# A change to a kernel

A Trainium2 kernel in raw Bass. Each change is traced through the code before it is run; then its result is given, and at the end why.

## The inputs

From the reference program:

~~~python
D_MODEL = 1024
BATCH = 1
SEQ = 512
DEPTH = 2
HEAD_DIM = 64
Q_BLOCK = 128
ROPE_THETA = 10000.0
NORM_EPS = 1e-6
A_HEADS = 8
A_KV_HEADS = 2
IDX_HEADS = 4
IDX_DIM = 64
DSA_TOPK = 256
B_HEADS = 8
B_KV_HEADS = 2
SWA_WINDOW = 128
C_HEADS = 8
C_KV_HEADS = 2
CMP_STRIDE = 16
CMP_LEN = 2 * CMP_STRIDE
CMP_HIDDEN = 128
SLC_BLOCK = 64
SLC_TOPN = 16
NSA_WINDOW = 512
D_HEADS = 8
Q_LORA = 256
KV_LORA = 128
NOPE_DIM = 64
ROPE_DIM = 32
V_DIM = 64
N_EVEN = (DEPTH + 1) // 2
N_ODD = DEPTH // 2
AB_SPLITS = (A_HEADS * HEAD_DIM, A_KV_HEADS * HEAD_DIM, A_KV_HEADS * HEAD_DIM, IDX_HEADS * IDX_DIM, IDX_DIM, IDX_HEADS, A_HEADS * HEAD_DIM, B_HEADS * HEAD_DIM, B_KV_HEADS * HEAD_DIM, B_KV_HEADS * HEAD_DIM, B_HEADS * HEAD_DIM)
AB_COLS = sum(AB_SPLITS)
AB_WIDTH = (A_HEADS + B_HEADS) * HEAD_DIM
CD_SPLITS = (C_HEADS * HEAD_DIM,) + (C_KV_HEADS * HEAD_DIM,) * 6 + (C_HEADS * 3, C_HEADS * HEAD_DIM, Q_LORA, KV_LORA, ROPE_DIM, D_HEADS * V_DIM)
DEPTH_2 = 4
N_MOD = 6
def setup_inputs(seed=0):
    out = dict(first_inputs(seed))
    for name, value in second_inputs(seed + 1).items():
        if name != "x":
            out[name + "_2"] = value
    return out
def setup_inputs(seed=0):
    import zlib
    import numpy as np
    out = dict(_drawn_inputs(seed))
    spreads = {}
    factors = {}
    for name, (base, spread) in spreads.items():
        noise = np.random.default_rng([zlib.crc32(name.encode()), seed]).standard_normal(out[name].shape)
        drawn = base * np.exp(spread * noise) if base else spread * noise
        out[name] = jnp.asarray(drawn.astype(out[name].dtype))
    for name, factor in factors.items():
        out[name] = (out[name] * factor).astype(out[name].dtype)
    return out
~~~

## The kernel

This version passes the check below. Parts that the changes do not touch are left out, as marked.

~~~python
from contextlib import ExitStack
import numpy as np
import concourse.bass as bass
from concourse import mybir
F32 = mybir.dt.float32
BF16 = mybir.dt.bfloat16
ALU = mybir.AluOpType
ACT = mybir.ActivationFunctionType
AX = mybir.AxisListType.X
P = 128
D = 1024
KD = D // P
S = 512
C = 256
ST = S // P
HD = 64
# ... lines 17 to 21 left out
BANK = 512
PROJ_BANKS = 6
TOPK = S // 4
CMP_STRIDE, CMP_LEN, CMP_HID = 16, 32, 128
CMP_HALF = CMP_LEN // 2
NCMP = S // CMP_STRIDE - 1
GRID = 64
ROWS = S // GRID
WIN = 16
TAPS = 31
# ... lines 32 to 34 left out
GW = 256
# ... lines 36 to 52 left out
    out, at = np.zeros((n, n), np.float32), 0
# ... lines 54 to 63 left out
    spread = np.zeros((P, tiles, P), np.float32)
# ... lines 65 to 93 left out
    pairs = np.zeros((P, P), np.float32)
# ... lines 95 to 102 left out
    sel = np.zeros((32, GRID, GRID), np.float32)
    for u in range(2 * WIN - 1):
        sel[u] = inside & (jk - cq + WIN - 1 == u)
    sel[31] = np.where(inside, 0.0, NEG)
# ... lines 107 to 109 left out
    scale = 1.0 / np.sqrt(np.float64(GW * S))
# ... lines 111 to 126 left out
IN_SHAPES = {
    "x": (KD, P, S), "ctx": (KD, P, C), "vectors": (P, NVEC), "sinks": (P, SINKS),
    "ab_in": (D, 2948), "ab_out": (D, D), "cd_in": (D, 2744), "cd_out": (D, D),
    "cmp_w1": (2, CMP_LEN * HD, CMP_HID), "cmp_w2": (2, CMP_HID, HD), "uq": (256, 768), "ukv": (128, 1024),
    "ada_w": (4, D, 6 * D), "mlp_w1": (4, D, FF), "mlp_w2": (4, FF, D), "at_qkv": (D, 1536), "at_o": (D, D),
    "na_qkv": (D, 3 * D), "na_rpb": (32, 16 * 15), "na_o": (D, D), "pw1": (D, 2 * D), "pw2": (D, D), "ft_w": (D, D),
}
class Tile:
    def __init__(self, pairs, out, taker, op, dst, arg=None, tile=None):
        self.tile = tile
        self.pairs, self.out, self.taker, self.op, self.dst, self.arg = pairs, out, taker, op, dst, arg
def build_program(nc, dram, out_dram, stages_kept=10000):
    ctx = ExitStack()
    with ctx:
        def sb(name, shape, dt=F32):
            return ctx.enter_context(nc.sbuf_tensor(name, shape, dt))
        def sem(name):
            return ctx.enter_context(nc.semaphore(name))
        ARENA = 24960
        X = sb("X", [P, KD, S])
        H = sb("H", [P, KD, S])
# ... lines 148 to 150 left out
        arena = sb("arena", [P, ARENA + 2 * BANK])
        partial = arena[:, ARENA:ARENA + 2 * BANK].rearrange("p (v n) -> p v n", v=2)
        ident = sb("ident", [P, P])
        identb = sb("identb", [P, P], BF16)
        half_select = sb("half_select", [P, 2, P], BF16)
        mean_d = sb("mean_d", [P, P])
# ... lines 157 to 165 left out
        sd = sb("sd", [P, S])
        rstd = sb("rstd", [P, S])
        eps = sb("eps", [P, 1])[:, :]
        q_diagonal = sd[:, :].rearrange("p (b n) -> p b n", b=Q_BUFS)
        psum = ctx.enter_context(nc.psum_tensor("psum", [P, 8 * BANK], F32))
        def bank(b, n=BANK, at=0):
            return psum[:, b * BANK + at:b * BANK + at + n]
# ... lines 173 to 176 left out
        def reserve(n, at=None):
            if at is not None:
                top[0] = at
            a = arena[:, top[0]:top[0] + n]
            top[0] += n
            assert top[0] <= ARENA, top[0]
            return a
        stage_of = {e: sem(f"{e}_stage") for e in ("pe", "act", "dve", "pool")}
        act_steps, dve_steps, pool_steps = sem("act_steps"), sem("dve_steps"), sem("pool_steps")
        inputs_in, tables_in = sem("inputs_in"), sem("tables_in")
        weights_in = [sem(f"weights_in{i}") for i in range(RING)]
        tile_ready, act_took, dve_took = sem("tile_ready"), sem("act_took"), sem("dve_took")
        ada_summed, ada_ready, ada_taken = sem("ada_summed"), sem("ada_ready"), sem("ada_taken")
        squares_ready, mean_ready, sd_ready = sem("squares_ready"), sem("mean_ready"), sem("sd_ready")
        square_read, scaled_ready, norm_ready = sem("square_read"), sem("scaled_ready"), sem("norm_ready")
        centred, sumsq_ready = sem("centred"), sem("sumsq_ready")
        spread_ready, yn_ready, swap_ready = sem("spread_ready"), sem("yn_ready"), sem("swap_ready")
        cos_ready, rope_done = sem("cos_ready"), sem("rope_done")
        scores_ready, negmax_ready, probs_ready = sem("scores_ready"), sem("negmax_ready"), sem("probs_ready")
        exp_done, turned = sem("exp_done"), sem("turned")
        copied = sem("copied")
        o_ready, o_taken = sem("o_ready"), sem("o_taken")
        pv_done = sem("pv_done")
        bias_in, bias_used = [sem("bias_in0"), sem("bias_in1")], sem("bias_used")
# ... lines 201 to 206 stand in the diff
        stages, blocks = [], []
        def block(view, upper=None):
            shape = view.shape
# ... lines 210 to 222 left out
        def next_ada():
            if not ada_left:
                return None
            layer, j = ada_left.pop(0)
            b = block(dram["ada_w"][layer, :, 512 * j:512 * j + 512].rearrange("(k p) n -> p k n", p=P))
            return b, layer, j
        def stage(kind, **kw):
            kw["kind"] = kind
            kw.setdefault("loads", [])
            stages.append(kw)
            return kw
        def wide(src, tiles_of, k=KD, cols=512, width=None, **kw):
            total = width or src.shape[1]
            groups_ = []
            for c0 in range(0, total, cols):
                c1 = min(total, c0 + cols)
                b = block(src[:, c0:c1].rearrange("(k p) n -> p k n", p=P))
                groups_.append([b, (c0, c1)])
                a = next_ada()
                groups_[-1].append(a)
            st = stage("project", groups=[], **kw)
            for b, (c0, c1), a in groups_:
                st["groups"].append((b, tiles_of(b, c0, c1), a))
            return st
        def t_tile(b, k, col, width, act, n, taker, op, dst, arg=None, part=0, tile=None):
# ... lines 248 to 250 left out
        def n_tile(b, k, col, width, act, tt, taker, op, dst, arg=None):
# ... lines 252 to 254 left out
        def norm(src, dst, n, gain, shift=None, sq=None):
# ... lines 256 to 261 left out
        WORK = 7680
        work = reserve(6144)
# ... lines 264 to 287 left out
        def headnorm(tiles, n, consts, rows, parts, swap=None, cos=None, sin=None, wk=None):
# ... lines 289 to 291 left out
        headnorm([(QA[:, t], V("qa_g")) for t in range(4)] + [(KA[:, 0], V("ka_g")), (KI[:, 0], V("ki_g"))]
                 + [(QB[:, t], V("qb_g")) for t in range(4)] + [(KB[:, 0], V("kb_g"))]
                 + [(QI[:, t], None) for t in range(2)],
                 S, pair_constants, PAIR_ROWS, P, swap_t, cos_t, sin_t, work)
        stage("dsa", wk=work)
        def causal(qt):
# ... lines 298 to 305 stand in the diff
                        units=2 * n // P, gate=gate, sink=sink, clamp=clamp, bias=bias, krows=krows, split=split)
        passes = []
        for t in range(4):
            passes.append(attn_pass(
# ... lines 310 to 323 left out
        work = reserve(6144)
# ... lines 325 to 331 left out
        GH = reserve(2 * ST * 12).rearrange("p (e t n) -> p e t n", e=2, t=ST)
# ... lines 333 to 380 left out
        passes = []
# ... lines 382 to 420 left out
        passes = []
# ... lines 422 to 426 left out
        attention(passes, work, 512)
        wide(dram["cd_out"], lambda b, c0, c1: residual_tiles(b, c0, c1, X, H, S, None))
        while ada_left:
            stage("project", groups=[(None, [], next_ada())])
        def mod(layer, chunk, v):
# ... lines 432 to 438 stand in the diff
            start_ada(layer + 1) if layer < 3 else None
            top[0] = 0
            hid = reserve(32 * S).rearrange("p (t s) -> p t s", s=S)
            hidc = reserve(32 * C).rearrange("p (t s) -> p t s", s=C) if with_ctx else None
            def up(b, c0, c1):
                out = []
                out += [t_tile(b, KD, P * j, P, H, S, "act", "relu2", hid[:, c0 // P + j]) for j in range(4)]
# ... lines 446 to 459 stand in the diff
        prep(0, True)
        norm(X, H, S, sg(0, 0), mod(0, 0, 0), sq=low_arena)
        norm(CX, CH, C, sg(0, 1), mod(0, 0, 1))
        top[0] = 0
        work = reserve(WORK)
        rope_t = reserve(2 * S + P)
        hn_t = reserve(PAIR_TILES * (PAIR_ROWS + P))
        Q = reserve(8 * S).rearrange("p (t s) -> p t s", s=S)
# ... lines 468 to 473 stand in the diff
                out += [t_tile(b, KD, P * j, P, H, S, "act", "copy", Q[:, c0 // P + j]) for j in range(4)]
                out += [t_tile(b, KD, P * j, P, CH, C, "act", "copy", QX[:, c0 // P + j]) for j in range(4)]
                return out
# ... lines 477 to 491 left out
        passes = []
# ... lines 493 to 498 left out
        for t in range(8):
            passes.append(attn_pass(
                lambda g, q0, q1, t=t: QX[:, t, q0:q1],
# ... lines 502 to 515 stand in the diff
        top[0] = 0
        work = reserve(7680)
# ... lines 518 to 526 stand in the diff
                if c0 < 1024:
                    out.append(t_tile(b, KD, P * j, P, H, S, "act", "scale", QN[:, c0 // P + j], 0.125))
                elif c0 < 2048:
                    kt = c0 // P - 8 + j
                    out.append(t_tile(b, KD, P * j, P, H, S, "act", "copy", KN[:, kt, 0:S]))
# ... lines 532 to 539 left out
        passes = []
# ... lines 541 to 550 left out
        norm(X, H, S, sg(0, 0), mod(2, 0, 0), sq=H)
# ... lines 552 to 556 left out
        work = reserve(4096)
# ... lines 558 to 563 left out
        stage("conv", U=U, CV=CV, sig=SIG, taps=work[:, 0:TAPS * P].rearrange("p (t n) -> p t n", t=TAPS))
        stage("layernorm", src=CV, dst=H, sq=SIG)
        wide(dram["pw2"], lambda b, c0, c1: [
# ... lines 567 to 582 stand in the diff
        tl = []
        for g in range(4):
            for d2 in range(2):
                prs = []
                for tt in range(ST):
                    prs.append((FA[:, tt, g, d2 * P:d2 * P + P], dq[:, tt, 0:S]))
                    prs.append((FA[:, tt, g, GW + d2 * P:GW + d2 * P + P], dq[:, tt, S:2 * S]))
# ... lines 590 to 604 left out
        for s_, st in enumerate(stages):
# ... lines 606 to 613 left out
                for b, tiles, a in st["groups"]:
# ... lines 615 to 652 left out
            elif st["kind"] == "latnorm":
                n_squares += 3
        assert used == list(range(len(used))), used[:60]
        tables_before = []
# ... lines 657 to 663 stand in the diff
            st["sd0"], st["pe0"] = sd_count, misc_count
            sd_count += dict(norm=1, headnorm=2, latnorm=1, layernorm=1).get(st["kind"], 0)
            misc_count += dict(compress=7, rpb=16, layernorm=1).get(st["kind"], 0)
        def gate(eng, own, s):
# ... lines 668 to 672 left out
            if tables_before[s]:
                eng.wait_ge(tables_in, tables_before[s])
# ... lines 675 to 702 left out
        def attn_buffers(st):
            km = st["keys_max"]
            nb = 4 if km <= BANK else 2
            probs = [st["wk"][:, i * km:(i + 1) * km] for i in range(nb)]
            return probs, st["wk"][:, nb * km:nb * km + km // P * 4 * CHUNK].rearrange(
# ... lines 708 to 714 stand in the diff
                return None, HD * j, HD * j + HD
            return j % 2, P * (j // 2), P * (j // 2) + P
        def unit_keys(p, j):
# ... lines 718 to 721 left out
        def _(pe):
# ... lines 723 to 726 left out
            n = dict(block=0, ada=0, norm=0, sq=0, mean=0, spread=0, swap=0, unit=0, pair=0, pas=0, idx=0, down=0,
                     yn=0, rope=0, sumsq=0, misc=0, split=0)
            def weights(b):
                pe.wait_ge(weights_in[b % RING], landed[b])
            def modulation(a):
                layer, j = a[1], a[2]
                pe.wait_ge(ada_summed, n["ada"] + 1)
# ... lines 734 to 736 left out
                for v in range(vs):
                    for m in range(4):
                        last = nc.tensor.matmul(bank(7)[:, 2 * m + v:2 * m + v + 1], partial[:, v, P * m:P * m + P],
                                                ones[:, :], start=(v == 0 and m == 0), stop=(v == vs - 1 and m == 3),
                                                skip_group_check=True)
                last.then_inc(ada_ready, 1)
# ... lines 743 to 748 left out
            def project(st):
                waited = 0
                for b, tiles, a in st["groups"]:
                    if b is not None:
                        weights(b)
                    for t in tiles:
                        part, rows, cols = t.out
                        at = tiles_made[0] % PROJ_BANKS
                        if at in bank_freed:
                            pe.wait_ge(*bank_freed[at])
                        out = psum[part:part + rows, at * BANK:at * BANK + cols]
                        for k, (lhs, rhs) in enumerate(t.pairs):
                            if st["chases"] and waited < k + 1:
                                waited = k + 1
                                pe.wait_ge(norm_ready, st["norm_x"] + waited)
                            if st["chases"] and cols == C and waited <= KD and st["norm_c"] is not None:
                                waited = KD + 1
                                pe.wait_ge(norm_ready, st["norm_c"] + KD)
                            last = nc.tensor.matmul(out, lhs, rhs, start=(k == 0), stop=(k == len(t.pairs) - 1))
                        last.then_inc(tile_ready, 1)
                        tiles_made[0] += 1
                        taken[t.taker] += 1
                        bank_freed[at] = (act_took if t.taker == "act" else dve_took, taken[t.taker])
                    ride(a)
            def down(st):
                hid, hidc = st["hid"], st["hidc"]
                for half, kb, b, a in st["groups"]:
                    weights(b)
                    w = slot(b, KD)
                    for m in range(4):
# ... lines 779 to 782 left out
                        for k in range(KD):
                            if half == 0 and m == 0:
                                kt = KD * kb + k
                                pe.wait_ge(act_took, st["hid_done"][kt if hidc is None else 8 * (kt // 4) + 4 + kt % 4])
                            last = nc.tensor.matmul(bank(m), w[:, k, P * m:P * m + P], hid[:, KD * kb + k, :],
                                                    start=(kb == 0 and k == 0), stop=(kb == 3 and k == KD - 1))
                        if hidc is not None:
                            for k in range(KD):
                                last = nc.tensor.matmul(bank(4 + m // 2, C, C * (m % 2)), w[:, k, P * m:P * m + P],
                                                        hidc[:, KD * kb + k, :], start=(kb == 0 and k == 0 and m % 2 == 0),
                                                        stop=(kb == 3 and k == KD - 1), skip_group_check=True)
                        if kb == 3 or m == 3:
                            last.then_inc(tile_ready, 1)
                            tiles_made[0] += 1
                        if kb == 3:
                            taken["dve"] += 1
                            bank_freed[m] = bank_freed[4 + m // 2] = (dve_took, taken["dve"])
                    ride(a)
# ... lines 801 to 811 stand in the diff
                    pe.wait_ge(squares_ready, n["sq"] + k + 1)
                    last = nc.tensor.matmul(bank(6, st["n"]), mean_d[:, :], st["dst"][:, k, 0:st["n"]],
                                            start=(k == 0), stop=(k == KD - 1))
                last.then_inc(mean_ready, 1)
                n["sq"] += KD
            def headnorm(st):
                N, parts, rows = st["n"], st["parts"], st["rows"]
                normed = [t for t in st["tiles"] if t[1] is not None]
                sqb = st["wk"][:, 0:2 * S].rearrange("p (b s) -> p b s", b=2)
                for i in range(len(normed)):
                    pe.wait_ge(squares_ready, n["sq"] + i + 1)
                    last = nc.tensor.matmul(bank(0, N)[0:rows], st["consts"](i)[0], sqb[0:parts, i % 2, 0:N],
                                            start=(i == 0), stop=(i == len(normed) - 1))
                    last.then_inc(square_read, 1)
# ... lines 826 to 840 left out
                    n["rope"] += len(st["tiles"])
# ... lines 842 to 854 left out
                nc.tensor.matmul(bank(3 + i % 2, N)[0:parts], st["swap"], src, start=True,
                                 stop=True).then_inc(swap_ready, 1)
# ... lines 857 to 936 left out
                        nc.tensor.matmul(bank(n["idx"] % 2, nk), QI[lo:lo + 64, h // 2, qt * P:qt * P + P],
                                         KI[lo:lo + 64, 0, 0:nk], start=True, stop=True).then_inc(idx_ready, 1)
                        n["idx"] += 1
            def compress(st):
                wk = st["wk"]
                F = wk[:, 0:4 * CMP_HALF * NCMP].rearrange("p (v l n) -> p v l n", v=2, l=CMP_HALF)
# ... lines 943 to 955 left out
                for v in range(2):
# ... lines 957 to 960 left out
                    for g in range(2):
# ... lines 962 to 964 left out
                        else:
                            last = nc.tensor.matmul(psum[0:NCMP, 3 * BANK + 64 * g:3 * BANK + 64 * g + 64],
                                                    hid[:, v, g, :], w2, start=(g == 0), stop=True, skip_group_check=True)
                    last.then_inc(misc_pe, 1)
                for half in range(2):
                    for g in range(2):
                        last = nc.tensor.matmul(bank(6)[HD * g:HD * g + HD, half * 12 * ST:(half + 1) * 12 * ST],
                                                ident[:, HD * half:HD * half + HD], GC[:, :, 12 * g:12 * g + 12],
                                                start=(half == 0), stop=True, skip_group_check=True)
                last.then_inc(misc_pe, 1)
                n["misc"] += 7
            def latnorm(st):
                sqb = st["wk"][:, 0:3 * S].rearrange("p (b s) -> p b s", b=3)
                for i in range(3):
                    pe.wait_ge(squares_ready, n["sq"] + i + 1)
                    last = nc.tensor.matmul(bank(0 if i < 2 else 1), mean_d[:, :], sqb[:, i, :], start=(i != 1),
                                            stop=(i != 0))
                last.then_inc(mean_ready, 1)
                n["sq"] += 3
# ... lines 984 to 990 stand in the diff
                        n["misc"] += 1
            def conv(st):
                for c in range(CONV_PE):
# ... lines 994 to 999 left out
            def layernorm(st):
                for k in range(KD):
                    last = nc.tensor.matmul(bank(0), mean_d[:, :], st["src"][:, k, :], start=(k == 0), stop=(k == KD - 1))
                last.then_inc(misc_pe, 1)
                n["misc"] += 1
                for k in range(KD):
                    pe.wait_ge(squares_ready, n["sq"] + k + 1)
                    last = nc.tensor.matmul(bank(1), mean_d[:, :], st["sq"][:, k, :], start=(k == 0), stop=(k == KD - 1))
                last.then_inc(mean_ready, 1)
                n["sq"] += KD
            work_of = dict(project=project, down=down, norm=norm_sum, headnorm=headnorm, attention=attention, dsa=dsa,
                           compress=compress, latnorm=latnorm, rpb=rpb, conv=conv, layernorm=layernorm)
            for s, st in enumerate(stages):
                if s == 0 or not (st["kind"] in ("norm", "down", "prep", "conv") or st.get("chases")):
# ... lines 1014 to 1021 stand in the diff
                pe.sem_inc(stage_of["pe"], 1)
        @nc_block.scalar
        def _(act):
            steps = [0]
            n = dict(tile=0, sq=0, mean=0, unit=0, read=0, scaled=0, idx=0, misc_pe=0, misc_act=0, norm=0, pv=0, normed=0)
            def step(ins):
                ins.then_inc(act_steps, 1)
                steps[0] += 1
            def settle():
# ... lines 1031 to 1036 stand in the diff
                    for t in tiles:
                        n["tile"] += 1
                        if t.taker != "act":
                            continue
                        act.wait_ge(tile_ready, n["tile"])
                        part, rows, cols = t.out
                        at = (n["tile"] - 1) % PROJ_BANKS * BANK
# ... lines 1044 to 1046 left out
                        elif t.op == "scale":
                            nc.scalar.activation(t.dst, src, ACT.Copy, scale=t.arg).then_inc(act_took, 1)
# ... lines 1049 to 1052 left out
                        elif t.op == "plus":
                            nc.scalar.activation(t.dst, src, ACT.Identity, bias=t.arg).then_inc(act_took, 1)
                        elif t.op == "sigmoidb":
                            nc.scalar.activation(t.dst, src, ACT.Sigmoid, bias=t.arg).then_inc(act_took, 1)
# ... lines 1057 to 1061 left out
                for dst, src in st.get("extra", []):
                    step(nc.scalar.activation(dst, src, ACT.Copy))
                if n["read"]:
                    act.wait_ge(act_took, n["read"])
            def down(st):
                n["tile"] += 14
# ... lines 1068 to 1080 stand in the diff
                        act.wait_ge(scaled_ready, n["scaled"] + k + 1)
                        nc.scalar.activation(st["dst"][:, k, 0:N], st["dst"][:, k, 0:N], ACT.Identity,
                                             bias=st["shift"](k)).then_inc(norm_ready, 1)
                    act.wait_ge(norm_ready, n["normed"])
                    n["scaled"] += KD
            def headnorm(st):
                N, parts, rows = st["n"], st["parts"], st["rows"]
                normed = [t for t in st["tiles"] if t[1] is not None]
                sqb = st["wk"][:, 0:2 * S].rearrange("p (b s) -> p b s", b=2)
                for i, (data, g) in enumerate(normed):
                    if i >= 2:
                        act.wait_ge(square_read, n["sq"] + i - 1)
                    nc.scalar.activation(sqb[0:parts, i % 2, 0:N], data, ACT.Square).then_inc(squares_ready, 1)
                n["sq"] += len(normed)
                act.wait_ge(square_read, n["sq"])
                nc.scalar.activation(st["wk"][0:rows, 2 * S:2 * S + N], bank(0, N)[0:rows], ACT.Sqrt,
                                     bias=eps[0:rows]).then_inc(sd_ready, 1)
            def attention(st):
                units = units_of(st)
                probs, turned_b = attn_buffers(st)
                d = depths(st)
                base, pv0 = n["unit"], n["pv"]
                def copy_turned(u):
                    pi, j = units[u]
                    p = st["passes"][pi]
                    a, b, nk = unit_keys(p, j)
                    rows, chunk = min(P, p["krows"]), u // 4
                    act.wait_ge(turned, base + u + 1)
                    if chunk >= 2:
                        act.wait_ge(pv_done, pv0 + chunk - 1)
                    t0 = (4 + (u % d["nt"])) * BANK
                    g, q0, q1 = unit_rows(p, j)
                    q0, q1 = q0 % CHUNK, (q1 - 1) % CHUNK + 1
                    if p["split"]:
                        src = psum[0:rows, t0:t0 + (b - a) * P].rearrange("p (t g s) -> p t g s", g=2, s=HD)
                        dst = turned_b[0:rows, chunk % 2, a:b, :, q0:q1]
                    else:
                        src = psum[0:rows, t0:t0 + (b - a) * P].rearrange("p (t s) -> p t s", s=P)
                        dst = turned_b[0:rows, chunk % 2, a:b, g, q0:q1]
                    nc.scalar.activation(dst, src, ACT.Copy).then_inc(copied, 1)
                U, lag = len(units), d["turn"]
                for u in range(U + lag):
                    if u < U:
                        pi, j = units[u]
                        p = st["passes"][pi]
                        a, b, nk = unit_keys(p, j)
                        act.wait_ge(negmax_ready, base + u + 1)
                        if u >= d["nb"]:
                            act.wait_ge(turned, base + u - d["nb"] + 1)
                        c = (base + u) % 8
                        if p["sink"] is not None:
                            step(nc.scalar.activation(small[:, 32 + c:33 + c], p["sink"], ACT.Exp, bias=small[:, c:c + 1]))
                        s0 = (u % d["nb"]) * d["wide"]
                        nc.scalar.activation(probs[u % d["nb"]][:, 0:nk], psum[:, s0:s0 + nk], ACT.Exp,
                                             bias=small[:, c:c + 1], accum_out=small[:, 8 + c:9 + c]).then_inc(exp_done, 1)
                    if u >= lag:
                        copy_turned(u - lag)
                n["unit"] += U
                n["pv"] += U // 4
                act.wait_ge(copied, n["unit"])
# ... lines 1141 to 1151 left out
            def compress(st):
# ... lines 1153 to 1158 left out
                nc.scalar.activation(KCT[:, 0:NCMP], bank(2, NCMP), ACT.Copy).then_inc(misc_act, 1)
                act.wait_ge(misc_pe, 6)
                nc.scalar.activation(VCN[0:NCMP, :], bank(3, P)[0:NCMP], ACT.Copy).then_inc(misc_act, 1)
# ... lines 1162 to 1165 left out
            def latnorm(st):
# ... lines 1167 to 1171 left out
                act.wait_ge(mean_ready, n["norm"])
                step(nc.scalar.activation(st["wk"][:, 3 * S:4 * S], bank(0), ACT.Sqrt, bias=eps, scale=float(D // 256)))
                nc.scalar.activation(st["wk"][:, 4 * S:5 * S], bank(1), ACT.Sqrt, bias=eps,
                                     scale=float(D // 128)).then_inc(sd_ready, 1)
            def rpb(st):
# ... lines 1177 to 1192 stand in the diff
                    for tap in range(TAPS):
                        if c >= 1:
                            act.wait_ge(taps_used, (c - 1) * TAPS + tap + 1)
                        nc.scalar.activation(st["taps"][:, tap, :], ident[:, :], ACT.Copy,
                                             scale=V("cv_w")[:, k * TAPS + tap:k * TAPS + tap + 1]).then_inc(taps_ready, 1)
# ... lines 1198 to 1201 left out
            def layernorm(st):
                for k in range(KD):
                    act.wait_ge(centred, k + 1)
                    nc.scalar.activation(st["sq"][:, k, :], st["src"][:, k, :], ACT.Square).then_inc(squares_ready, 1)
                n["norm"] += 1
                act.wait_ge(mean_ready, n["norm"])
                nc.scalar.activation(sd[:, :], bank(1), ACT.Sqrt, bias=eps).then_inc(sd_ready, 1)
                for k in range(KD):
                    act.wait_ge(scaled_ready, n["scaled"] + k + 1)
                    nc.scalar.activation(st["dst"][:, k, :], st["dst"][:, k, :], ACT.Silu, bias=V("cv_lnb")[:, k:k + 1],
                                         scale=V("cv_lng")[:, k:k + 1]).then_inc(norm_ready, 1)
                n["scaled"] += KD
                n["normed"] += KD
                act.wait_ge(norm_ready, n["normed"])
# ... lines 1216 to 1225 left out
            step(nc.scalar.activation(diagm[:, :], arena[:, 0:P], ACT.Copy))
            step(nc.scalar.activation(prevm[:, :], arena[:, P:2 * P], ACT.Copy))
            settle()
            act.sem_inc(inputs_in, 32)
# ... lines 1230 to 1238 stand in the diff
                if f:
                    f(st)
                settle()
                act.sem_inc(stage_of["act"], 1)
# ... lines 1243 to 1249 stand in the diff
            def settle():
                dve.wait_ge(dve_steps, steps[0])
            def chain(ins):
                step(ins)
                settle()
            pending = []
            def ride(a):
                if pending:
                    layer, j = pending.pop()[1:]
                    vs = ada_vectors(layer, j)
                    dve.wait_ge(ada_ready, n["ada"] + 1)
                    bias = V(f"ada_b{layer}")[:, 4 * j:4 * j + 4].unsqueeze(2).to_broadcast([P, 4, vs])
# ... lines 1262 to 1265 left out
                if a:
                    b, layer, j = a
# ... lines 1268 to 1271 left out
                    for k in range(KD):
                        for v in range(vs):
# ... lines 1274 to 1276 left out
                            else:
                                dve.wait_ge(dve_steps, steps[0] - vs + 1)
                                ins = nc.vector.scalar_tensor_tensor(partial[:, v, :], w[:, k, :], cond[:, k, v:v + 1],
# ... lines 1280 to 1290 left out
                for b, tiles, a in st["groups"]:
# ... lines 1292 to 1318 left out
            def down(st):
                for half, kb, b, a in st["groups"]:
                    if kb < 3:
                        n["tile"] += 1
                    else:
                        for m in range(4):
# ... lines 1325 to 1328 left out
                            ins = nc.vector.scalar_tensor_tensor(X[:, o, :], bank(m), st["gate"](o), X[:, o, :], ALU.mult,
                                                                 ALU.add)
                            if st["hidc"] is not None and m % 2:
                                for c in (m - 1, m):
                                    step(ins)
                                    ins = nc.vector.scalar_tensor_tensor(
# ... lines 1335 to 1338 left out
                dve.wait_ge(dve_took, n["took"])
                if n["ada"]:
                    dve.wait_ge(ada_taken, n["ada"])
# ... lines 1342 to 1351 stand in the diff
                    dve.wait_ge(norm_ready, st["norm0"] + KD)
                else:
                    n["scaled"] += KD
                    dve.wait_ge(scaled_ready, n["scaled"])
            def headnorm(st):
                N, parts, rows, wk = st["n"], st["parts"], st["rows"], st["wk"]
# ... lines 1358 to 1360 left out
                dve.wait_ge(sd_ready, n["sd"] + 1)
                nc.vector.reciprocal(wk[0:rows, 3 * S:3 * S + N], wk[0:rows, 2 * S:2 * S + N]).then_inc(sd_ready, 1)
                n["sd"] += 2
                T = len(st["tiles"])
                rope = st["swap"] is not None
                def scale(i):
# ... lines 1367 to 1369 left out
                    dve.wait_ge(spread_ready, n["spread"] + 1)
# ... lines 1371 to 1414 left out
                        chain(nc.vector.tensor_tensor(psum[:, s0:s0 + S], psum[:, s0:s0 + S], p["bias"](j), ALU.add))
# ... lines 1416 to 1442 left out
                        nc.vector.tensor_scalar(pb, pb, by, p["gate"](j), ALU.mult, ALU.mult).then_inc(probs_ready, 1)
# ... lines 1444 to 1453 left out
                        nc.vector.tensor_tensor(p["dst"][:, 0:N], src, p["z"][:, 0:N], ALU.mult).then_inc(o_taken, 1)
                    else:
                        nc.vector.tensor_copy(p["dst"][:, 0:N], src).then_inc(o_taken, 1)
# ... lines 1457 to 1472 left out
            def dsa(st):
# ... lines 1474 to 1476 left out
                for qt in range(1, ST):
                    nk = (qt + 1) * P
                    for h in range(4):
# ... lines 1480 to 1484 left out
                        else:
                            ins = nc.vector.scalar_tensor_tensor(acc[h % 2][:, 0:nk], wk[:, i * S:i * S + nk], w,
# ... lines 1487 to 1496 left out
            def compress(st):
                wk = st["wk"]
                F = wk[:, 0:4 * CMP_HALF * NCMP].rearrange("p (v l g n) -> p v l g n", v=2, l=CMP_HALF, g=2)
                step(nc.vector.tensor_copy(cmpmb[:, :, 0:NCMP], cmpm[:, :, :]))
                for v, (own, pe_) in enumerate(((KC, "pe_k"), (VC, "pe_v"))):
                    dve.wait_ge(misc_pe, v + 1)
                    for g in range(2):
                        for half in range(2):
# ... lines 1505 to 1510 left out
                            ins = nc.vector.tensor_tensor(F[lo:lo + HD, v, :, g, :], win, add, ALU.add)
# ... lines 1512 to 1556 left out
                    nc.vector.tensor_tensor(st["dst"][:, k, :], st["src"][:, k, :], rstd[:, :],
                                            ALU.mult).then_inc(scaled_ready, 1)
# ... lines 1559 to 1599 left out
                        ins = nc.gpsimd.tensor_tensor(st["sq"][:, 0, 0:N], st["sq"][:, 0, 0:N], st["sq"][:, k, 0:N],
                                                      ALU.add)
# ... lines 1602 to 1628 left out
                        nc.gpsimd.tensor_tensor(t1b[:, i % 2, 0:N], src, st["cos"][0:parts, 0:N],
                                                ALU.mult).then_inc(cos_ready, 1)
                        n["swap"] += 1
                    if st["swap"] is not None:
                        n["rope"] += len(st["tiles"])
# ... lines 1634 to 1689 left out
    rpb = np.ones((32, 16 * 15), np.float32)
# ... lines 1691 to 1727 left out
    dram = {n: nc.dram_tensor(f"in_{n}", a.shape, mybir.dt.from_np(a.dtype), kind="ExternalInput").ap()
            for n, a in arrays.items()}
# ... lines 1730 to 1733 left out
~~~

## The check

Each version is built for the chip and then run in the instruction-level simulator with its race detector on. The run must end, and the outputs must be finite and agree with the reference within bounds. A version can fail by a data race, a semaphore race, a deadlock, NaN or inf, wrong values, a read of memory that it has not written, or a refusal by the build. The simulator fills memory that was never written with NaN and refuses most reads of bytes that still belong to an earlier tile.

## Change 1, to the kernel above

~~~diff
--- before.py
+++ after.py
@@ -201,6 +201,7 @@
         idx_ready, relu_ready, idx_taken = sem("idx_ready"), sem("relu_ready"), sem("idx_taken")
         scratch_in, out_done = sem("scratch_in"), sem("out_done")
         q_ready = sem("q_ready")
+        rstd_diagonal, rstd_ready = sem("rstd_diagonal"), sem("rstd_ready")
         glu_done, taps_ready, taps_used = sem("glu_done"), sem("taps_ready"), sem("taps_used")
         misc_pe, misc_act, misc_dve = sem("misc_pe"), sem("misc_act"), sem("misc_dve")
         rpb_table = nc.dram_tensor("rpb_table", (16, GRID, 15, GRID), F32).ap()
@@ -298,8 +299,8 @@
             return 0, qt + 1
         def causal_pv():
             return [(kt, kt * P, S) for kt in range(ST)]
-        def attention(passes, wk, keys_max):
-            stage("attention", passes=passes, wk=wk, keys_max=keys_max)
+        def attention(passes, wk, keys_max, loads=()):
+            stage("attention", passes=passes, wk=wk, keys_max=keys_max, loads=list(loads))
         def attn_pass(q, k, v, keys, pv, dst=None, z=None, masks=None, first=True, last=True, n=S, gate=None, sink=None,
                       clamp=False, bias=None, krows=P, split=True):
             return dict(q=q, k=k, v=v, keys=keys, pv=pv, dst=dst, z=z, masks=masks, first=first, last=last, n=n,
@@ -432,7 +433,7 @@
             return lambda k: mods[:, layer % 2, chunk * KD + k, v:v + 1]
         def sg(half, v):
             return lambda k: sgain[:, half, v, k:k + 1]
-        def mlp(layer, with_ctx):
+        def mlp(layer, with_ctx, loads=(), after_tables=False):
             norm(X, H, S, sg(1, 0), mod(layer, 3, 0), sq=low_arena)
             if with_ctx:
                 norm(CX, CH, C, sg(1, 1), mod(layer, 3, 1))
@@ -446,14 +447,15 @@
                 if with_ctx:
                     out += [t_tile(b, KD, P * j, P, CH, C, "act", "relu2", hidc[:, c0 // P + j]) for j in range(4)]
                 return out
-            wide(dram["mlp_w1"][layer], up)
+            wide(dram["mlp_w1"][layer], up, after_tables=after_tables)
             groups = []
             for half in range(2):
                 for kb in range(4):
                     b = block(dram["mlp_w2"][layer, 1024 * kb:1024 * kb + 1024, 512 * half:512 * half + 512]
                               .rearrange("(k p) n -> p k n", p=P))
                     groups.append((half, kb, b, next_ada()))
-            stage("down", groups=groups, hid=hid, hidc=hidc, gate=mod(layer, 5, 0), gatec=mod(layer, 5, 1))
+            stage("down", groups=groups, hid=hid, hidc=hidc, gate=mod(layer, 5, 0), gatec=mod(layer, 5, 1),
+                  loads=list(loads))
         def prep(layer, with_ctx):
             stage("prep", layer=layer, needs=[(0, 0), (1, 0)] + ([(0, 1)] if with_ctx else [])
                   + ([(1, 1)] if layer == 0 else []))
@@ -468,6 +470,7 @@
         QX = reserve(8 * C).rearrange("p (t s) -> p t s", s=C)
         K2 = reserve(2 * (S + C)).rearrange("p (t s) -> p t s", s=S + C)
         V2 = reserve(6 * 256).rearrange("p (t n) -> p t n", t=6)
+        na_sel, na_rpb = reserve(GRID * GRID), reserve(16 * 15)
         def at_tiles(b, c0, c1):
             out = []
             if c0 < 1024:
@@ -502,14 +505,16 @@
                 lambda g, k0, k1, t=t: K2[:, t // 4, S + k0:S + k1],
                 lambda g, kt, t=t: V2[:, 4 + kt, HD * (2 * (t // 4) + g):HD * (2 * (t // 4) + g) + HD],
                 lambda qt: (0, 2), [(kt, 0, C) for kt in range(2)], CH[:, t], n=C))
-        attention(passes, work, 768)
+        attention(passes, work, 768, [(na_sel[0:32], dram["na_select"]), (na_rpb[0:32], dram["na_rpb"])])
+        stage("rpb", sel=na_sel, rpb=na_rpb,
+              tab=arena[:, KD * S:KD * S + 2 * GRID * GRID].rearrange("p (m n) -> p m n", m=2))
         def at_out(b, c0, c1):
             out = []
             out += residual_tiles(b, c0, c1, X, H, S, mod(0, 2, 0))
             out += residual_tiles(b, c0, c1, CX, CH, C, mod(0, 2, 1))
             return out
         wide(dram["at_o"], at_out)
-        mlp(0, True)
+        mlp(0, True, after_tables=True)
         prep(1, True)
         norm(X, H, S, sg(0, 0), mod(1, 0, 0), sq=H)
         norm(CX, CH, C, sg(0, 1), mod(1, 0, 1))
@@ -518,9 +523,6 @@
         QN = reserve(8 * S).rearrange("p (t s) -> p t s", s=S)
         KN = reserve(8 * (S + C)).rearrange("p (t s) -> p t s", s=S + C)
         VN = reserve(6 * 1024).rearrange("p (t n) -> p t n", t=6)
-        na_sel, na_rpb = KN.rearrange("p t s -> p (t s)")[:, 0:4096], VN.rearrange("p t s -> p (t s)")[:, 0:240]
-        na_tab = QN.rearrange("p t s -> p (t s)")
-        stage("rpb", sel=na_sel, rpb=na_rpb, tab=na_tab, load_first=True)
         def na_tiles(b, c0, c1):
             out = []
             for j in range(4):
@@ -567,16 +569,15 @@
             t_tile(b, KD, P * j, P, H, S, "dve", "residb", X[:, c0 // P + j],
                    (V("cv_b2")[:, c0 // P + j:c0 // P + j + 1], mod(2, 2, 0)(c0 // P + j), SIG[:, j % 2]), tile=c0 // P + j)
             for j in range(4)])
-        mlp(2, False)
+        dg = reserve(2 * 512, at=32 * S).rearrange("p (k n) -> p k n", k=2)
+        dq = reserve(ST * 2 * S).rearrange("p (k n) -> p k n", k=ST)
+        mlp(2, False, loads=[(dg, dram["dft_group"].rearrange("(k p) n -> p k n", p=P)),
+                             (dq, dram["dft_seq"].rearrange("(k p) n -> p k n", p=P))])
         prep(3, False)
         norm(X, H, S, sg(0, 0), mod(3, 0, 0), sq=H)
         top[0] = 0
         FA = reserve(ST * 4 * 512).rearrange("p (t g n) -> p t g n", t=ST, g=4)
-        dg = reserve(2 * 512).rearrange("p (k n) -> p k n", k=2)
-        dq = reserve(ST * 2 * S).rearrange("p (k n) -> p k n", k=ST)
         tmpf = reserve(2 * S).rearrange("p (t s) -> p t s", s=S)
-        stage("idle", loads=[(dg, dram["dft_group"].rearrange("(k p) n -> p k n", p=P)),
-                             (dq, dram["dft_seq"].rearrange("(k p) n -> p k n", p=P))])
         tl = [Tile([(H[:, 2 * g + k, tt * P:tt * P + P], dg[:, k, :]) for k in range(2)], (0, P, 512), "act", "copy",
                    FA[:, tt, g, :]) for g in range(4) for tt in range(ST)]
         stage("project", groups=[(None, tl, None)])
@@ -657,7 +658,7 @@
         n_tab = 0
         for st in stages:
             tables_before.append(n_tab)
-            n_tab += 16 * (2 if st["kind"] == "rpb" else len(st["loads"]))
+            n_tab += 16 * len(st["loads"])
         N_INPUTS = 11
         sd_count = misc_count = 0
         for st in stages:
@@ -708,7 +709,7 @@
                 "p (c t g s) -> p c t g s", c=2, g=2, s=CHUNK)
         def depths(st):
             if st["keys_max"] <= BANK:
-                return dict(nb=4, wide=BANK, nt=2, scale=2, turn=3)
+                return dict(nb=4, wide=BANK, nt=2, scale=1, turn=3)
             return dict(nb=2, wide=2 * BANK, nt=1, scale=1, turn=2)
         def unit_rows(p, j):
             if p["split"]:
@@ -801,11 +802,16 @@
             def norm_sum(st):
                 if st["sd0"]:
                     pe.wait_ge(sd_ready, st["sd0"])
+                    pe.wait_ge(norm_ready, st["norm0"])
                 if st["sq"] is not None:
                     pe.wait_ge(sumsq_ready, n["sumsq"] + 1)
-                    nc.tensor.matmul(bank(6, st["n"]), mean_d[:, :], st["sq"][:, 0, 0:st["n"]], start=True,
-                                     stop=True).then_inc(mean_ready, 1)
+                    for i in range(ST):
+                        last = nc.tensor.matmul(bank(6)[:, i:i + 1], st["sq"][:, 0, P * i:P * i + P], mean_d[:, 0:1],
+                                                start=(i == 0), stop=(i == ST - 1), skip_group_check=True)
+                    last.then_inc(mean_ready, 1)
                     n["sumsq"] += 1
+                    pe.wait_ge(rstd_diagonal, n["sumsq"])
+                    nc.tensor.matmul(bank(6), mean_d[:, :], rstd[:, :], start=True, stop=True).then_inc(rstd_ready, 1)
                     n["sq"] += KD
                     return
                 for k in range(KD):
@@ -984,7 +990,7 @@
             def rpb(st):
                 for m in range(2):
                     for c in range(8):
-                        if n["idx"] >= 0 and m * 8 + c >= 2:
+                        if m * 8 + c >= 2:
                             pe.wait_ge(misc_act, 4 + m * 8 + c - 1)
                         nc.tensor.matmul(bank(c % 2)[0:120], st["rpb"][0:32, 120 * m:120 * m + 120],
                                          st["sel"][0:32, 512 * c:512 * c + 512], start=True, stop=True).then_inc(misc_pe, 1)
@@ -1014,8 +1020,6 @@
                     gate(pe, "pe", s)
                 elif tables_before[s] > tables_before[s - 1]:
                     pe.wait_ge(tables_in, tables_before[s])
-                if st["kind"] == "rpb":
-                    pe.wait_ge(tables_in, tables_before[s] + 32)
                 f = work_of.get(st["kind"])
                 if f:
                     f(st)
@@ -1031,6 +1035,8 @@
                 if steps[0]:
                     act.wait_ge(act_steps, steps[0])
             def project(st):
+                if st.get("after_tables"):
+                    act.wait_ge(scratch_in, 16 * 16)
                 if st.get("pads") is not None:
                     pads = st["pads"]
                 for b, tiles, a in st["groups"]:
@@ -1068,13 +1074,16 @@
             def norm(st):
                 N = st["n"]
                 into = st["dst"] if st["sq"] is None else st["sq"]
+                if st["sq"] is not None:
+                    step(nc.scalar.activation(sd[:, 8:9], eps, ACT.Sqrt))
                 for k in range(KD):
                     if st["sq"] is not None:
                         act.wait_ge(dve_took, st["x_done"][k])
                     nc.scalar.activation(into[:, k, 0:N], st["src"][:, k, 0:N], ACT.Square).then_inc(squares_ready, 1)
                 n["norm"] += 1
                 act.wait_ge(mean_ready, n["norm"])
-                nc.scalar.activation(sd[:, 0:N], bank(6, N), ACT.Sqrt, bias=eps).then_inc(sd_ready, 1)
+                cols = N if st["sq"] is None else ST
+                nc.scalar.activation(sd[:, 0:cols], bank(6, cols), ACT.Sqrt, bias=eps).then_inc(sd_ready, 1)
                 n["normed"] += KD
                 if st["shift"] is not None:
                     for k in range(KD):
@@ -1177,16 +1186,13 @@
                 for m in range(2):
                     for c in range(8):
                         act.wait_ge(misc_pe, st["pe0"] + m * 8 + c + 1)
-                        if m == 1 and c == 0:
-                            act.wait_ge(scratch_in, 128)
-                        nc.scalar.activation(st["tab"][0:120, 512 * c:512 * c + 512], bank(c % 2)[0:120],
+                        nc.scalar.activation(st["tab"][0:120, m, 512 * c:512 * c + 512], bank(c % 2)[0:120],
                                              ACT.Copy).then_inc(misc_act, 1)
                     act.wait_ge(misc_act, 4 + 8 * (m + 1))
                     for h in range(8):
                         act.dma_start(rpb_table[8 * m + h].rearrange("c r j -> r c j"),
-                                      st["tab"][15 * h:15 * h + 15, :].rearrange("p (c j) -> p c j", c=GRID)
+                                      st["tab"][15 * h:15 * h + 15, m, :].rearrange("p (c j) -> p c j", c=GRID)
                                       ).then_inc(scratch_in, 16)
-                act.wait_ge(scratch_in, 256)
             def conv(st):
                 for c in range(CONV_PE):
                     k = KD - CONV_PE + c
@@ -1230,9 +1236,6 @@
             for s, st in enumerate(stages):
                 if s == 0 or not (st["kind"] in ("prep", "conv") or (st["kind"] == "norm" and st["sq"] is not None)):
                     gate(act, "act", s)
-                if st["kind"] == "rpb":
-                    act.dma_start(st["sel"][0:32, :], dram["na_select"]).then_inc(tables_in, 16)
-                    act.dma_start(st["rpb"][0:32, :], dram["na_rpb"]).then_inc(tables_in, 16)
                 for dst, src in st["loads"]:
                     act.dma_start(dst, src).then_inc(tables_in, 16)
                 f = work_of.get(st["kind"])
@@ -1243,7 +1246,7 @@
         @nc_block.vector
         def _(dve):
             steps = [0]
-            n = dict(tile=0, took=0, ada=0, unit=0, pair=0, spread=0, swap=0, cos=0, sd=0, idx=0, scaled=0, rope=0, yn=0, pv=0)
+            n = dict(tile=0, took=0, ada=0, unit=0, pair=0, spread=0, swap=0, cos=0, sd=0, idx=0, scaled=0, rope=0, yn=0, pv=0, diag=0)
             def step(ins):
                 ins.then_inc(dve_steps, 1)
                 steps[0] += 1
@@ -1342,10 +1345,21 @@
             def norm(st):
                 N = st["n"]
                 dve.wait_ge(sd_ready, n["sd"] + 1)
-                chain(nc.vector.reciprocal(rstd[:, 0:N], sd[:, 0:N]))
+                if st["sq"] is None:
+                    chain(nc.vector.reciprocal(rstd[:, 0:N], sd[:, 0:N]))
+                    by = rstd[:, 0:N]
+                else:
+                    chain(nc.vector.reciprocal(sd[:, ST:2 * ST], sd[:, 0:ST]))
+                    nc.vector.scalar_tensor_tensor(
+                        rstd[:, :].rearrange("p (t q) -> p t q", t=ST), ident[:, :].unsqueeze(1).to_broadcast([P, ST, P]),
+                        float(D), sd[:, ST:2 * ST].unsqueeze(2).to_broadcast([P, ST, P]), ALU.mult,
+                        ALU.mult).then_inc(rstd_diagonal, 1)
+                    n["diag"] += 1
+                    dve.wait_ge(rstd_ready, n["diag"])
+                    by = bank(6)
                 for k in range(KD):
                     nc.vector.scalar_tensor_tensor(st["dst"][:, k, 0:N], st["src"][:, k, 0:N], st["gain"](k),
-                                                   rstd[:, 0:N], ALU.mult, ALU.mult
+                                                   by, ALU.mult, ALU.mult
                                                    ).then_inc(norm_ready if st["shift"] is None else scaled_ready, 1)
                 n["sd"] += 1
                 if st["shift"] is None:
~~~

### Trace

1. Hunks in order.
- New semaphores `rstd_diagonal`, `rstd_ready`.
- `attention(...)` and `mlp(...)` take `loads`; `mlp` also takes `after_tables`.
- `na_sel`, `na_rpb` get 4096 + 240 arena columns beside Q..V2. The `rpb` stage moves behind the layer-0 attention, with `tab` at arena columns 4096..12288.
- The old `rpb` stage leaves the gap between the layer-1 norms and the `na` project.
- `dg`, `dq` move to columns 16384.. and load in the layer-2 `down`. The `idle` stage goes.
- `n_tab` counts only `loads`. `depths` changes scale from 2 to 1.
- Norm with `sq`: per-token mean in bank 6 columns 0..3, diagonal in `rstd`, broadcast matmul back to bank 6, DVE reads bank 6.
- `rpb` on ACT: no scratch waits; the wait moves to the `after_tables` project.

2. Norm arithmetic. The matmul `st["sq"][:, 0, P * i:P * i + P]` against `mean_d[:, 0:1]` gives [128, 1], the mean of squares of tokens 128i..128i+127, in column i. `start=(i == 0)` clears the bank's bits, and columns 1 to 3 then overwrite, as the Trainium skill's PSUM page states for clear bits. ACT takes Sqrt of 4 columns; DVE puts reciprocals in `sd[:, 4:8]`. The diagonal holds D/sd, and `mean_d` holds 1/D (latnorm's `scale=float(D // 256)` agrees), so the product is 1/sd of token q on every partition. Values agree.

3. Is bank 6 or `rstd` reused too early? The broadcast matmul follows `pe.wait_ge(rstd_diagonal, n["sumsq"])`, which follows the reciprocal, which follows `sd_ready` from ACT's bank 6 read. DVE then waits `rstd_ready`, at 1 for the first such norm and 2 for the second. The next norm's PE write waits `norm_ready` at `norm0`, so all eight DVE reads precede it, directly or through ACT's shift. The next write of `rstd` is on DVE after `rstd_ready`, so PE has finished reading it. DVE has one PSUM input beside an SBUF one, which is legal. Project uses banks 0 to 5 and ride uses 7. This part is ordered.

4. The table warm-up `nc.scalar.activation(sd[:, 8:9], eps, ACT.Sqrt)` writes column 8, which DVE's `sd[:, 0:8]` traffic does not touch; ACT's later Sqrt covers columns 0..3. Earlier attention reads of `sd` through `q_diagonal` lie behind gated projects. Who fills `eps` is in omitted lines. ACT's prior order comes from the gate at stage 0.

5. `rpb` placement. The columns total 7680 + 1152 + 4096 + 2048 + 1536 + 1536 + 4336 = 22384, leaving 2576 for `hn_t`, whose constants are left out. The loads go out on ACT after its attention gate, and PE's gate at `rpb` waits `tables_before`, which includes both. `tab` overlaps `work` and Q, but the attention is a finished stage by then. The table DMAs still read columns 4096..12288 during `at_out` and the norms. `low_arena` is presumably columns 0..4096, though its definition is left out. The first arena write there is `hid`, all by ACT, behind `act.wait_ge(scratch_in, 16 * 16)`: 16 DMAs of 16 make 256. Copies of c wait `misc_pe`; PE waits `misc_act` at 4 + i - 1 for i from 2 to 15, so bank i % 2 is free. That closes.

6. `depths` scale 1: presumably DVE scales unit u-1 after the row maximum of u. ACT's exp of u-1 needs `turned` of u-5 at most, which depends on earlier probabilities only. No cycle appears in the printed half; the wide case already runs with scale 1 and a smaller turn.

7. `dg` occupies 16384..17408 and `dq` 17408..21504. Layer 2 has no `hidc`, so `hid` ends at 16384. ACT's `down` gate precedes the DMAs. FA is 0..8192 and `tmpf` 8192..9216, so neither touches them. At `prep(3)` PE takes the `elif tables_before[s] > tables_before[s - 1]` wait, so tables are in before use.

8. Which stages now follow a norm directly? First, the `na` project: it followed `rpb`, now it follows the CX norm. Its H tiles have eight pairs with k as the H chunk, so the first tile waits `norm_x + 1` to `norm_x + 8`. Context tiles of width C wait `norm_c + KD`; whether a K context tile precedes the V ones is in omitted lines. Nothing visible breaks.

9. Second, the Fourier project, `stage("project", groups=[(None, tl, None)])`. It followed `idle` and now follows `norm(X, H, S, sg(0, 0), mod(3, 0, 0), sq=H)`. PE skips its gate for a stage with `st.get("chases")`. Does such a stage wait for all of H? The wait is `if st["chases"] and waited < k + 1`, where k counts pairs inside one tile. These tiles have two pairs, `H[:, 2 * g + k, ...]` for k in 0, 1. Tile 0 (g=0) waits `norm_x + 1`, then `norm_x + 2`, and `waited` stays 2. Tiles 1 to 3 read H[0], H[1]. Tile 4 (g=1, tt=0) reads H[2], H[3] with no further wait.

10. Could something else order tile 4? Its bank is `at` = 4 plus the earlier count modulo 6, and `bank_freed` for the first six tiles names takers of earlier stages. Only tile 6 on waits for an ACT copy from this stage, and ACT makes that after its `act.wait_ge(norm_ready, n["normed"])`. So tiles 4 and 5 read H[2] and H[3] with nothing behind ACT's shift write `nc.scalar.activation(st["dst"][:, k, 0:N], ...)` of chunks 2 and 3. The removed `idle` stage had separated the norm from this project.

11. The assignment of `chases` is left out. Printed lines show that it exists for every project and that gates are skipped by it. If it goes by the preceding stage being a norm, the race is certain; if it excludes weightless groups, PE gates and the access is safe. No printed line closes this.

12. Weighing: the new norm, the moved `rpb` and the moved tables close on printed lines. The riskiest access is PE's read of H[2] and H[3] in the Fourier project, now directly behind a norm, with a chase wait that covers two chunks. The forecast is a data race on H, held with moderate confidence because the setting of `chases` is unseen.

Verdict before the run: it fails with a data race (chance of passing: 45 in 100).

### Result

The version failed with a data race.

~~~text
RaceCondition: Single-core race (core 0)
READ(H) without proper synchronization with prior op WRITE(H) which is Activation instruction #1557, but this READ is only synchronized with Activation instructions through #1556.
Prior Instruction I-14640 : ACT Activation wait:S[scaled_ready]>=83 out=[dt.float32@H_set+1024:[[4096, 128], [1, 512]]] in=[dt.float32@H_set+1024:[[4096, 128], [1, 512]], dt.float32@mods_set+100:[[192, 128], [1, 1]], 1, 0] func=ActivationFunctionType.Identity  update:S[norm_ready]++1
Current Instruction I-9881 :  PE Matmult wait:S[dve_took]>=80 out=[dt.float32@psum_set+2560:[[4096, 128], [1, 512]]] in=[dt.float32@arena_set+16384:[[25984, 128], [1, 512]], dt.float32@H_set+1024:[[4096, 128], [1, 128]]] start_tensor_calc=True stop_tensor_calc=False tile_size=(128, 128) tile_position=(0, 0) 
~~~

## Trying a fix

Steps 9 and 10 found this fault. The PE read at `H` +1024 is chunk 2, with `dg` at arena column 16384 and bank 5 (psum +2560): tile 4's first pair. It is ordered only through #1556, chunk 1's shift, while #1557 writes chunk 2.

~~~diff
--- before.py
+++ after.py
@@ -581,5 +581,5 @@
         tl = [Tile([(H[:, 2 * g + k, tt * P:tt * P + P], dg[:, k, :]) for k in range(2)], (0, P, 512), "act", "copy",
                    FA[:, tt, g, :]) for g in range(4) for tt in range(ST)]
-        stage("project", groups=[(None, tl, None)])
+        stage("project", groups=[(None, tl, None)], whole_norm=True)
         tl = []
         for g in range(4):
@@ -760,6 +760,7 @@
                         out = psum[part:part + rows, at * BANK:at * BANK + cols]
                         for k, (lhs, rhs) in enumerate(t.pairs):
-                            if st["chases"] and waited < k + 1:
-                                waited = k + 1
+                            need = KD if st.get("whole_norm") else k + 1
+                            if st["chases"] and waited < need:
+                                waited = need
                                 pe.wait_ge(norm_ready, st["norm_x"] + waited)
                             if st["chases"] and cols == C and waited <= KD and st["norm_c"] is not None:
~~~

Tile 0 of the Fourier project now waits `norm_ready` at `norm_x + 8`, so all eight shift writes of `H` precede every read by its tiles. The norm needs nothing from this project, so no cycle arises, and no semaphore count or arena space changes. Other projects keep their waits. A later fault in the Fourier tail or the moved tables may still have been hidden, which is the main remaining risk. Chance of passing: 86 in 100.

The patched version passed the check.

The run confirms that the wait to `norm_x + 8` closes the race, and that nothing else stopped this version; the patched version was not run on a chip. It cures the fault with more order than needed: g=0 tiles read only chunks 0 and 1, yet wait for all eight, so the overlap with the norm's later shifts is given up. The pair-counting test itself stays for any unflagged project.

## Why change 1 failed

The rule is from the Trainium skill's overview: engines run in parallel and only semaphores order them. Unless something else orders the read, a progressive wait must therefore reach at least the chunk that an operand reads, while `waited < k + 1` counts pairs inside one tile.

The same test stands in the passing kernel. There the `idle` stage lay between norm and project, so the project did not directly follow the norm and likely did not chase it.

A chip may multiply a chunk before its shift lands (not run).

The trace in hindsight. The forecast was right by the real cause. Steps 9 and 10 decided it: `waited` stays 2 after tile 0, and tile 4 reads behind a bank wait that names an earlier stage's taker. The column totals and the count of 16 × 16 = 256 in steps 5 and 7 hold when recounted.

The result settles step 11: the weightless project does chase. The trace left that open, which explains its moderate confidence. Steps 4, 5, 6 and 8 rested partly on left-out lines (`eps`, `low_arena` and `hn_t`, the DVE scaling, the order of context tiles), so step 12's "close on printed lines" claims too much for the new norm and the moved `rpb`. The patched version leaves those parts unchanged and the simulator reports no fault in them; for the chip this settles nothing.

To carry over. When a change removes or moves a stage, so that a consumer that waits progressively comes to follow its producer directly, recount the consumer's wait index against the chunk each operand actually reads, for a later tile as well as the first.
